# A change to a kernel

A Trainium2 kernel in raw Bass for eight cores. Each change is traced through the code before it is run; then its result is given, and at the end why.

## The inputs

From the reference program:

~~~python
D_MODEL = 2048
BATCH = 4
SEQ = 2048
DEPTH = 1
GRID_W = 64
CTX_LEN = 256
HEAD_DIM = 128
N_Q_HEADS = 12
N_KV_HEADS = 4
Q_PER_KV = N_Q_HEADS // N_KV_HEADS
N_FOURIER_GROUPS = 4
FOURIER_GROUP_DIM = 128
ATTN_WIDTH = N_Q_HEADS * HEAD_DIM
KV_WIDTH = N_KV_HEADS * HEAD_DIM
FOURIER_WIDTH = N_FOURIER_GROUPS * FOURIER_GROUP_DIM
IN_WIDTH = ATTN_WIDTH + 2 * KV_WIDTH + FOURIER_WIDTH
MIX_WIDTH = ATTN_WIDTH + FOURIER_WIDTH
D_FF = 4 * D_MODEL
Q_BLOCK = 128
ROPE_THETA = 10000.0
ROPE_AXIS_DIM = HEAD_DIM // 2
N_MOD = 6
EPS = 1e-6
kernel_name = "hybrid_gqa_fourier_dit_prefix_layer"
def setup_inputs(seed: int = 0) -> dict:
    key = jax.random.key(seed)
    ks = jax.random.split(key, 16)
    f32 = jnp.float32
    n = lambda k, shape, s: jax.random.normal(k, shape, f32) * s
    return {
        "x": n(ks[0], (BATCH, SEQ, D_MODEL), 1.0),
        "c": n(ks[1], (BATCH, D_MODEL), 1.0),
        "ctx": n(ks[2], (BATCH, CTX_LEN, D_MODEL), 1.0),
        "c_ctx": n(ks[3], (D_MODEL,), 1.0),
        "w_ada": n(ks[4], (DEPTH, D_MODEL, N_MOD * D_MODEL), D_MODEL ** -0.5),
        "b_ada": n(ks[5], (DEPTH, N_MOD * D_MODEL), 0.02),
        "norm1_g": 1.0 + n(ks[6], (DEPTH, D_MODEL), 0.02),
        "w_in": n(ks[7], (DEPTH, D_MODEL, IN_WIDTH), D_MODEL ** -0.5),
        "q_norm_g": 1.0 + n(ks[8], (DEPTH, HEAD_DIM), 0.02),
        "k_norm_g": 1.0 + n(ks[9], (DEPTH, HEAD_DIM), 0.02),
        "w_fourier": n(ks[10], (DEPTH, N_FOURIER_GROUPS, FOURIER_GROUP_DIM, FOURIER_GROUP_DIM), FOURIER_GROUP_DIM ** -0.5),
        "w_out": n(ks[11], (DEPTH, MIX_WIDTH, D_MODEL), MIX_WIDTH ** -0.5),
        "norm2_g": 1.0 + n(ks[12], (DEPTH, D_MODEL), 0.02),
        "w_mlp1": n(ks[13], (DEPTH, D_MODEL, D_FF), D_MODEL ** -0.5),
        "w_mlp2": n(ks[14], (DEPTH, D_FF, D_MODEL), D_FF ** -0.5),
        "final_norm_g": 1.0 + n(ks[15], (D_MODEL,), 0.02),
    }
~~~

## The kernel

This version passes the check below. Parts that the changes do not touch are left out, as marked.

~~~python
import numpy as np
from contextlib import ExitStack
import concourse.bass as bass
import concourse.mybir as mybir
from concourse.bass_utils import run_bass_kernel_spmd
F32 = mybir.dt.float32
BF16 = mybir.dt.bfloat16
ALU = mybir.AluOpType
AF = mybir.ActivationFunctionType
AX = mybir.AxisListType
D = 2048
SEQ = 2048
# ... lines 13 to 20 left out
NKEY = 2304
KB = 1024
ARENA_BYTES = 207 * KB + 768
SCALE = float(HD) ** -0.5
GH = NQH // NKV
NT = 18
NB = 16
NPAIR = 9
NUNIT = 32
# ... lines 30 to 51 stand in the diff
    for hq in range(2):
        for g in range(4):
            out += [('f', hq, g, c) for c in range(4)] + [('x', hq, g, 0)] + [('s', hq, g, c) for c in range(4)]
            out += [('o', hq, g, 0), ('o', hq, g, 1)]
    return out
# ... lines 57 to 63 stand in the diff
            plan[k].append(('back', NQK - 3 + (k - 4) // 2))
        if k in (2, 5):
            plan[k].append(('vb', k // 4))
        if k == 28:
            plan[k].append(('gt', 0))
        if k == 100:
# ... lines 70 to 79 stand in the diff
        elif hold:
            hold = 0
        elif not ended and k >= 36:
            if i4 == len(four):
                plan[k].append(('fetch',))
                ended = True
            else:
                f = four[i4]
                plan[k].append(('four',) + f)
                is_open = not ((f[0] == 'w' and f[2] == 3) or f[0] == 'x' or (f[0] == 's' and f[3] == 3) or (f[0] == 'o' and f[3] == 1))
                i4 += 1
# ... lines 91 to 97 stand in the diff
        for it in items:
            row.append((it, t6, t7))
            if it[0] in ('back', 'flip') or (it[0] == 'four' and ((it[1] == 'w' and it[3] == 3) or it[1] == 'x' or (it[1] == 's' and it[4] == 3) or (it[1] == 'o' and it[4] == 1))):
                t6 += 1
            if it[0] == 'vb' or (it[0] == 'ada' and it[1] in ('row', 'sel', 'add')):
                t7 += 1
        out.append(row)
    return out, t6, t7
def build_program():
# ... lines 107 to 115 left out
    bgate_d = din("bgate", [128, 2, D])
# ... lines 117 to 127 left out
    selr_d = din("selr", [128, 4, 128])
# ... lines 129 to 135 left out
    with ExitStack() as st:
        arena = st.enter_context(nc.sbuf_tensor("arena", [128, ARENA_BYTES // 4], F32))
        psum = st.enter_context(nc.psum_tensor("psum", [128, 4096], F32))
        def AV(off, nbytes, dt=F32):
            off, nbytes = int(off), int(nbytes)
            assert off % 4 == 0 and nbytes % 4 == 0 and off + nbytes <= ARENA_BYTES, (off, nbytes)
            a = arena[:, off // 4:(off + nbytes) // 4]
            if dt == BF16:
                a = a.bitcast(BF16)
            return a
        def PS(bank):
            return psum[:, bank * 512:(bank + 1) * 512]
# ... lines 148 to 150 left out
        ident = AV(o, 256, BF16); o += 256
        qkg = AV(o, 2048).rearrange("p (a n) -> p a n", a=4); o += 2048
        g1col = AV(o, 64); o += 64
        g2col = AV(o, 64); o += 64
        ccol_t = AV(o, 128); o += 128
        STP = AV(o, 1024, BF16).rearrange("p (k m) -> p k m", k=16); o += 1024
        bcol = AV(o, 384).rearrange("p (m k) -> p m k", m=6); o += 384
        sel8 = AV(o, 32); o += 32
        modcol = AV(o, 768).rearrange("p (m j r) -> p m j r", m=6, j=16); o += 768
# ... lines 160 to 165 stand in the diff
        WB = [AV(base, 16 * KB, BF16).rearrange("p (k n) -> p k n", k=16), AV(base + 16 * KB, 16 * KB, BF16).rearrange("p (k n) -> p k n", k=16)]
        QT0 = base + 32 * KB
        KT0 = QT0 + 24 * KB
        V0 = KT0 + 18 * KB
        VW = 130
        P0 = V0 + 18.5 * KB
        H0 = P0 + 16 * KB
        T0 = H0 + 72 * KB
        qT = AV(QT0, 24 * KB, BF16).rearrange("p (h n) -> p h n", h=NQH)
        kT = AV(KT0, 18 * KB, BF16).rearrange("p (h n) -> p h n", h=NKV)
        V1 = AV(V0, 18 * NKV * VW * 2, BF16).rearrange("p (c h d) -> p c h d", c=18, h=NKV)
        PQ = AV(P0, 8 * KB, BF16).rearrange("p (v c n) -> p v c n", v=2, c=4)
        hT = AV(H0, 72 * KB, BF16).rearrange("p (t k n) -> p t k n", t=NT, k=16)
        XT = [AV(QT0 + i * 8 * KB, 8 * KB) for i in range(4)]
        XN = [AV(o_, 4 * KB, BF16) for o_ in (QT0 + 32 * KB, QT0 + 36 * KB, P0, P0 + 4 * KB)]
        JUNK1 = AV(T0 + 16 * KB, 4 * KB, BF16)
        MODROW1 = AV(QT0 + 40 * KB, 2 * KB)
        VT = [AV(QT0 + ((i + 4) % 8) * 4 * KB, 4 * KB, BF16).rearrange("p (k n) -> p k n", k=16) for i in range(8)]
# ... lines 184 to 190 stand in the diff
        KROW = AV(P0 + 13 * KB, KB, BF16)
        ONE2 = AV(T0 + 20 * KB, 512, BF16).rearrange("p (a n) -> p a n", a=2)
        sgn = AV(T0 + 20 * KB + 512, 4)
        EXT = AV(P0 + 12 * KB, KB, BF16)[0:1, :]
        UFX = AV(QT0 + 38 * KB, 2 * KB)[0:1, :]
        MODROWK = AV(P0 + 14 * KB, 2 * KB)
        VROW = MODROWK
        SQ = AV(T0, 2 * KB)
        RA = [AV(T0 + 2 * KB + i * 2 * KB, 2 * KB) for i in range(2)]
# ... lines 200 to 211 left out
        MODROW2 = AV(H0 + 65 * KB, 2 * KB)
        SELR = AV(H0 + 67 * KB, 2 * KB).rearrange("p (j n) -> p j n", j=4)
# ... lines 214 to 216 left out
        assert E0 + 12 * KB <= P0
        WOF = AV(H0 + 32 * KB, 16 * KB, BF16).rearrange("p (k n) -> p k n", k=16)
        GT1 = AV(T0 + 4 * KB, 8 * KB)
        GT2 = AV(T0 + 12 * KB, 8 * KB)
# ... lines 221 to 229 left out
        FGB = AV(base, 8 * KB)
        JH = AV(base + 8 * KB, 4 * KB, BF16)
        def st3(n):
            return (n % 32) * 3
        def st12(u):
            return 96 + (u % 13) * 12
        def col(c):
            return stat[:, c:c + 1]
        x3 = lambda ap: ap.rearrange("p (h d) -> p h d", h=4)
        x5 = lambda ap: ap.rearrange("p (h a f d) -> p h a f d", h=4, a=2, f=2)
        def sem(name):
            return st.enter_context(nc.semaphore(name))
        l_cc, l_cst, l_ident, l_qkg = sem('l_cc'), sem('l_cst'), sem('l_ident'), sem('l_qkg')
# ... lines 243 to 249 stand in the diff
        l_gt = [sem('l_gt%d' % i) for i in range(2)]
        l_acc = [sem('l_acc%d' % i) for i in range(8)]
        l_w2 = [sem('l_w2s%d' % i) for i in range(2)]
        l_fg, s_out = sem('l_fg'), sem('s_out')
        d_init, a_silu = sem('d_init'), sem('a_silu')
        a_xst, d_xn, p_xfl, d_xev = sem('a_xst'), sem('d_xn'), sem('p_xfl'), sem('d_xev')
        p_ada1, d_mrow, p_sel, d_modc, d_gs = sem('p_ada1'), sem('d_mrow'), sem('p_sel'), sem('d_modc'), sem('d_gs')
        p_v, a_vev = sem('p_v'), sem('a_vev')
        d_fold, p_u, a_uf, d_pq = sem('d_fold'), sem('p_u'), sem('a_uf'), sem('d_pq')
        d_shb, p_shk, d_krow, p_shp, d_ub = sem('d_shb'), sem('p_shk'), sem('d_krow'), sem('p_shp'), sem('d_ub')
        d_sh, a_sh = sem('d_sh'), sem('a_sh')
        p_qk, a_qst, d_qred, a_ra, d_qrb, d_qcos, d_qctx = (sem('p_qk'), sem('a_qst'), sem('d_qred'), sem('a_ra'), sem('d_qrb'), sem('d_qcos'), sem('d_qctx'))
# ... lines 262 to 268 stand in the diff
        a_fs, d_fst, d_fin = sem('a_fs'), sem('d_fst'), sem('d_fin')
        PLAN, N6, N7 = attention_plan()
        SHIFT_TICKS = (15, 16, 17)
        U_TICKS = (1, 2, 4)
        WU_XN = (6, 9, 12, 14)
        FP = ((0, 2), (1, 3), (4, 6), (5, 7))
        UF_DONE = (2, 3, 5, 6)
        ACT_KC = (1, 3, 5, 7, 9, 11)
        DVE_KC = (0, 2, 4, 6, 8, 10, 12, 13, 14, 15)
        K4_TICKS = [0] * 6 + [2 if t % 3 == 0 else 1 for t in range(6, NT)]
        def ada1_need(m, p):
            return 16 * ((0 if m == 1 else (3, 3, 2)[p % 3]) + p // 3 + 1)
        def bank_u(n):
            return (18 + n) % 4
        def bank_qk(u):
            return (26 + u) % 4
# ... lines 285 to 291 stand in the diff
            return 16 * (t // 4 + 1)
        def pe_modulation(e, m, kc, bank, slots, p):
            for jb in range(4):
                ins = e.matmul(PS(bank)[32 * jb:32 * jb + 32, :], lhsT=STP[:, kc, :], rhs=slots[p % len(slots)][:, kc % 2, jb * 512:(jb + 1) * 512],
                               start=kc == 0, stop=kc == 15, skip_group_check=True)
            return ins
        def pe_select(e, bank, row):
            for q in range(4):
                ins = e.matmul(PS(bank)[:, q * 8:(q + 1) * 8], lhsT=row[:, q * 128:(q + 1) * 128], rhs=sel8, start=True, stop=True)
# ... lines 301 to 320 left out
        def pe_tokens(e):
            e.wait_ge(a_silu, 1)
# ... lines 323 to 350 left out
        def pe_project_u(e, i, n):
# ... lines 352 to 356 left out
            elif n % 2 == 0:
# ... lines 358 to 381 left out
        def pe_adk(e, tick):
# ... lines 383 to 390 left out
            elif tick == 17:
# ... lines 392 to 400 left out
        def pe_shift_row(e, bank, slot, done):
            for k in range(16):
                ins = e.matmul(PS(bank), lhsT=SHB[:, k, :], rhs=WB[slot][:, k, :], start=k == 0, stop=k == 15)
            ins.then_inc(done, 1)
# ... lines 405 to 428 left out
        def pe_qk(e):
            pe_k_first(e)
            tick = 0
            for u, (t, cb) in enumerate(QKU):
                if u < 4:
                    continue
                slot = (0, 1, 0, 1)[0 if cb == 3 else cb + 1]
                if cb < 3 and t == 0:
                    e.wait_ge(l_wb[slot], (80, 48, 96)[cb])
# ... lines 438 to 440 left out
                e.wait_ge(a_ra, u - 3)
                pe_qk_unit(e, u, t, slot, cb < 3)
                if cb == 3:
# ... lines 444 to 448 left out
                for _ in range(K4_TICKS[t] if cb == 3 else 1 if cb == 0 and t >= 1 else 0):
                    pe_adk(e, tick)
                    tick += 1
                if cb == 2 and t == 6:
# ... lines 453 to 455 left out
                    pe_shift_row(e, 7, 0, p_vp)
        def pe_scores(e, k):
# ... lines 458 to 460 left out
            if k == 0:
                e.wait_ge(a_ra, NQK - 2)
                e.wait_ge(a_qev, NT + 1)
            if k == 1:
                e.wait_ge(a_ra, NQK)
                e.wait_ge(a_qev, NQK - 3)
            if k >= 2:
                e.wait_ge(a_pt, k - 1)
            if pr == 0 and qt >= 5:
                e.wait_ge(d_b6, qt - 4)
# ... lines 471 to 475 left out
        def pe_values(e, k):
# ... lines 477 to 479 left out
            if pr == 0 and ui >= 2:
                e.wait_ge(d_on, 2 * (ui - 1))
            if k == 8:
                e.wait_ge(d_b7, 2)
            for i in range(2):
                ch = pr * 2 + i
                for g in range(GH):
                    ins = e.matmul(PS(4 + ui % 2)[:, g * 129:(g + 1) * 129], lhsT=PT[k % 4][:, i, g * 128:(g + 1) * 128], rhs=V1[:, ch, kh, 0:129],
                                   start=ch == 0 and g == 0, stop=ch == 17, skip_group_check=True)
# ... lines 489 to 499 stand in the diff
            elif what == 'sel':
                e.wait_ge(d_b7, t7)
                pe_select(e, 7, MODROW2).then_inc(p_b7, 1)
# ... lines 503 to 509 stand in the diff
                    e.wait_ge(d_b6, t6)
                    e.wait_ge(l_four, 48)
                ins = e.matmul(PS(6)[:, g * 128:(g + 1) * 128], lhsT=(cc_t, sc_t)[x], rhs=wf_t[:, g, :], start=True, stop=True)
                if g == 3:
                    ins.then_inc(p_b6, 1)
            elif what in ('f', 's'):
                a = 0 if what == 'f' else 1
                if c == 0:
                    e.wait_ge(d_b6, t6)
                    e.wait_ge(l_ft, 16)
                ins = e.matmul(PS(6), lhsT=PQ[:, a, c, g * 128:(g + 1) * 128], rhs=FT[:, c, a, x * 512:(x + 1) * 512], start=c == 0, stop=c == 3 and a == 1)
                if c == 3 and a == 1:
                    ins.then_inc(p_b6, 1)
            elif what == 'x':
                e.wait_ge(l_alt, 16)
                e.matmul(PS(6), lhsT=EXT[:, g * 128:(g + 1) * 128], rhs=ALT[:, x * 512:(x + 1) * 512], start=False, stop=True).then_inc(p_b6, 1)
            else:
                if c == 0:
                    e.wait_ge(d_b6, t6)
                ab = ABT[(x * 4 + g) % 2]
                ins = e.matmul(PS(6), lhsT=wcs[:, 4 * c + g, :], rhs=ab[:, c, :], start=c == 0, stop=c == 1)
                if c == 1:
                    ins.then_inc(p_b6, 1)
        def pe_attention(e):
            pe_scores(e, 0)
            pe_scores(e, 1)
            for k in range(NSTEP):
                if k + 2 < NSTEP:
                    pe_scores(e, k + 2)
                pe_values(e, k)
                for it, t6, t7 in PLAN[k]:
                    if it[0] == 'back':
                        if it[1] == NQK - 3:
                            e.wait_ge(a_qev, NQK - 3)
                        else:
                            e.wait_ge(d_b6, t6)
                        pe_qk_flip(e, it[1], 6).then_inc(p_b6, 1)
                    elif it[0] == 'vb':
                        e.wait_ge(d_vrow, 1)
                        e.wait_ge(l_selr, 16)
                        if t7:
                            e.wait_ge(d_b7, t7)
                        e.matmul(PS(7), lhsT=SELR[:, it[1], :], rhs=VROW, start=True, stop=True).then_inc(p_b7, 1)
                    elif it[0] == 'ada':
                        pe_ada2(e, it[1], it[2], it[3], t7)
                    elif it[0] == 'four':
                        pe_fourier(e, it[1], it[2], it[3], it[4], t6)
                    elif it[0] == 'flip':
                        e.wait_ge(d_b6, t6)
                        e.wait_ge(d_on, 2 * it[1] + 2)
                        for g in range(GH):
                            ins = e.transpose(out=PSB(6)[:, g * 128:(g + 1) * 128], in_=ON[it[1] % 2][:, g * 128:(g + 1) * 128], identity=ident)
                        ins.then_inc(p_b6, 1)
        def pe_n2flip(e, g, kps):
            for kp in kps:
                bank = 4 + kp % 4
                if g == 0 and kp < 4:
                    if kp == 0:
                        e.wait_ge(d_on, 2 * NUNIT)
                        e.wait_ge(d_b7, N7)
# ... lines 570 to 579 left out
        def pe_output(e):
            e.wait_ge(d_b6, N6)
            for cb in range(4):
                wv, ws, need = ((WOF, l_wof, 16), (WB[1], l_wb[1], 112), (WB[0], l_wb[0], 80), (WB[1], l_wb[1], 128))[cb]
                for t in range(8):
                    n = cb * 8 + t
# ... lines 586 to 592 left out
                    if cb == 3 and t == 5:
                        pe_n2flip(e, 0, range(0, 4))
                    if cb == 3 and t == 6:
# ... lines 596 to 615 left out
        def pe_mlp_down(e, idx, bs, t, cp):
            js = [(b, j) for b in bs for j in range(4)]
            b0 = 4 + (idx % 2) * 2
            for n, (b, j) in enumerate(js):
# ... lines 620 to 622 left out
                for ci in range(2):
                    cb = cp * 2 + ci
# ... lines 625 to 629 left out
                    ins = e.matmul(PS(b0 + ci), lhsT=A2T[b % 2][:, j, t * 128:(t + 1) * 128], rhs=W2C[b % 2][j][:, cb * 512:(cb + 1) * 512],
# ... lines 631 to 651 left out
        def act_root(e, src, c, k, chain, junk):
            e.activation(out=junk, in_=src, func=AF.Square, accum_out=col(c)).then_inc(chain, 1)
            e.wait_ge(chain, 3 * k + 1)
            e.activation(out=col(c + 1), in_=col(c), func=AF.Ln, scale=1.0 / D, bias=EPS).then_inc(chain, 1)
            e.wait_ge(chain, 3 * k + 2)
            e.activation(out=col(c + 2), in_=col(c + 1), func=AF.Exp, scale=-0.5).then_inc(chain, 1)
        def act_norm_x(e, t):
            e.wait_ge(l_xt[t % 4], xt_done(t))
            act_root(e, XT[t % 4], st3(t), t, a_xst, JUNK1)
        def act_v(e, t):
            e.wait_ge(p_v, t + 1)
            e.copy(out=V1[:, t, :, 0:128], in_=PS(t % 4).rearrange("p (h d) -> p h d", h=NKV)).then_inc(a_vev, 1)
        def act_tokens(e):
# ... lines 665 to 670 stand in the diff
            for t in range(NT):
                for n in norm_ahead(t):
                    act_norm_x(e, n)
                if t >= 1:
                    act_v(e, t - 1)
            act_v(e, NT - 1)
        def act_shift(e, kc):
            v = hT[:, 0:8, kc, :]
            e.activation(out=v, in_=v, func=AF.Identity, bias=modcol[:, 0, kc, 0:1], scale=1.0).then_inc(a_sh, 1)
# ... lines 680 to 691 left out
        def act_qk_scale(e, u):
# ... lines 693 to 700 left out
            ins.then_inc(a_ra, 1)
        def act_qk(e):
            for u, (t, cb) in enumerate(QKU):
# ... lines 704 to 729 left out
            act_qk_scale(e, NQK - 1)
        def act_attention(e):
            for k in range(NSTEP):
# ... lines 733 to 736 left out
                src = psum[:, b0 * 512:(b0 + 2) * 512].rearrange("p (c n) -> p c n", c=2)[:, :, 0:GH * 128]
                e.activation(out=PT[k % 4], in_=src, func=AF.Exp, scale=SCALE).then_inc(a_pt, 1)
# ... lines 739 to 745 left out
        def act_output(e):
            e.wait_ge(d_b7, N7)
# ... lines 748 to 768 left out
        def act_mlp(e):
# ... lines 770 to 782 left out
            for t in range(8):
                c, c2 = st3(58 + 2 * t), st3(59 + 2 * t)
                for cp in range(2):
                    hs = slice(cp * 1024, (cp + 1) * 1024)
# ... lines 787 to 794 left out
        def dve_norm_x(e, t):
# ... lines 796 to 799 left out
            e.tensor_scalar(out=XN[t % 4], in0=XT[t % 4], scalar1=col(c + 2), scalar2=None, op0=ALU.mult).then_inc(d_xn, 1)
        def dve_flip_x(e, t, b0):
            k = 1 if t >= 16 else 0
            for half in range(2):
                e.wait_ge(p_xfl, 2 * t + half + 1)
                e.tensor_tensor(out=hT[:, t, half * 8:(half + 1) * 8, :], in0=PSB(b0 + half).rearrange("p (k n) -> p k n", k=8),
                                in1=gs[:, k, half * 8:(half + 1) * 8].unsqueeze(2).to_broadcast([128, 8, 128]), op=ALU.mult).then_inc(d_xev, 1)
        def dve_columns(e, m, bank, done):
            e.tensor_tensor(out=modcol[:, m].rearrange("p (j q) r -> p q j r", q=4), in0=PS(bank)[:, 0:32].rearrange("p (q j r) -> p q j r", q=4, j=4),
                            in1=bcol[:, m].rearrange("p (j q) -> p q j", q=4).unsqueeze(3).to_broadcast([128, 4, 4, 2]), op=ALU.add).then_inc(done, 1)
        def dve_gs(e, k, m, r, gcol):
            e.scalar_tensor_tensor(out=gs[:, k, :], in0=modcol[:, m, :, r], scalar=1.0, in1=gcol, op0=ALU.add, op1=ALU.mult).then_inc(d_gs, 1)
        def dve_tokens(e):
# ... lines 813 to 819 left out
            e.scalar_tensor_tensor(out=sgn, in0=ident[:, 1:2], scalar=-1.0, in1=ident[:, 33:34], op0=ALU.mult, op1=ALU.subtract).then_inc(d_init, 1)
# ... lines 821 to 839 left out
        def dve_fold(e, i):
            t = (i // 4) * 8 + i % 4
            e.scalar_tensor_tensor(out=VT[i], in0=hT[:, t + 4], scalar=fcol[:, 16:17],
                                   in1=hT[:, t], op0=ALU.mult, op1=ALU.add).then_inc(d_fold, 1)
        def dve_shift(e, kc):
            v = hT[:, 0:8, kc, :]
            e.tensor_scalar(out=v, in0=v, scalar1=modcol[:, 0, kc, 0:1], scalar2=None, op0=ALU.add).then_inc(d_sh, 1)
        def dve_fourier_input(e):
# ... lines 848 to 851 left out
            for c, (n_, m_) in enumerate(FP):
# ... lines 853 to 858 left out
                for v in range(2):
                    ucur = UF[2] if v == 1 and c % 2 == 0 else UF[c % 2]
                    e.scalar_tensor_tensor(out=PQ[:, v, c, :], in0=PS(bank), scalar=fcol[:, c * 4 + v:c * 4 + v + 1], in1=ucur,
                                           op0=ALU.mult, op1=ALU.add).then_inc(d_pq, 1)
                if c == 0:
                    e.tensor_copy(out=UFX, in_=PS(bank)[0:1, :]).then_inc(d_pq, 1)
        def dve_k_first(e):
# ... lines 866 to 880 left out
            e.scalar_tensor_tensor(out=KROW, in0=KHI, scalar=sgn, in1=PS(6), op0=ALU.mult, op1=ALU.add).then_inc(d_krow, 1)
            e.tensor_copy(out=SHB, in_=modcol[:, 0, :, 0:1].to_broadcast([128, 16, 128])).then_inc(d_shb, 1)
        def dve_qk_two(e, u):
            t, cb = QKU[u]
            ra, rb, xb = RA[u % 2], RB[u % 2], XB[u % 3]
            e.wait_ge(a_ra, u + 1)
            if t < 16:
# ... lines 888 to 893 left out
                for f in range(2):
                    e.tensor_tensor(out=x5(rb)[:, :, :, f, :], in0=x5(ra)[:, :, :, 1 - f, :], in1=sin4[:, :, f, :].unsqueeze(1).to_broadcast([128, 4, 2, 32]),
                                    op=ALU.mult).then_inc(d_qrb, 1)
                e.wait_ge(d_qrb, 2 * r + 2)
                e.tensor_tensor(out=x3(ra), in0=x3(ra), in1=rope[:, 0, :].unsqueeze(1).to_broadcast([128, 4, 128]), op=ALU.mult).then_inc(d_qcos, 1)
            else:
                e.wait_ge(p_qfl, u - 2)
                e.wait_ge(l_qkg, 16)
                e.tensor_tensor(out=x3(xb), in0=x3(ra), in1=qkg[:, 2, :].unsqueeze(1).to_broadcast([128, 4, 128]), op=ALU.mult).then_inc(d_qctx, 1)
        def dve_qk(e):
            dve_k_first(e)
            tick = 0
            for u, (t, cb) in enumerate(QKU):
                c = st12(u)
                e.wait_ge(a_qst, 3 * u + 1)
                e.tensor_reduce(out=stat[:, c:c + 4], in_=x3(SQ), axis=AX.X, op=ALU.add).then_inc(d_qred, 1)
# ... lines 910 to 913 left out
                if u == 2:
                    e.wait_ge(p_shp, 1)
                    e.wait_ge(d_pq, 9)
                    for c in range(4):
                        e.scalar_tensor_tensor(out=PQ[:, 0, c, :], in0=PS(7), scalar=fcol[:, c * 4 + 3:c * 4 + 4], in1=PQ[:, 0, c, :],
                                               op0=ALU.mult, op1=ALU.add).then_inc(d_ub, 1)
                    e.scalar_tensor_tensor(out=EXT, in0=PS(7)[0:1, :], scalar=fcol[0:1, 17:18], in1=UFX, op0=ALU.mult, op1=ALU.add).then_inc(d_ub, 1)
                for _ in range(K4_TICKS[t] if cb == 3 else 1 if cb == 0 and t >= 1 else 0):
# ... lines 922 to 928 left out
                if cb == 0 and t == 5:
                    e.wait_ge(d_modc, 3)
                    dve_gs(e, 2, 4, 0, g2col)
                    e.tensor_tensor(out=dcol, in0=modcol[:, 0, :, 1], in1=modcol[:, 0, :, 0], op=ALU.subtract).then_inc(d_shb, 1)
                    e.wait_ge(p_shp, 1)
                    e.memset(SHB, 0.0).then_inc(d_shb, 1)
                    e.wait_ge(d_shb, 6)
                    e.tensor_copy(out=SHB[:, :, 0:1], in_=modcol[:, 0, :, 0:1]).then_inc(d_shb, 1)
                    e.tensor_copy(out=SHB[:, :, 32:33], in_=dcol.unsqueeze(2)).then_inc(d_shb, 1)
                if cb == 2 and t == 6:
                    e.wait_ge(p_vp, 1)
                    e.tensor_copy(out=VROW, in_=PS(7)).then_inc(d_vrow, 1)
            dve_qk_two(e, NQK - 1)
        def dve_attention(e):
            for k in range(NSTEP):
                for it, t6, t7 in PLAN[k]:
                    if it[0] == 'back':
                        tv, cv = QKU[it[1]]
                        e.wait_ge(p_b6, t6 + 1)
                        e.tensor_copy(out=qT[:, cv * 4:(cv + 1) * 4, tv * 128:(tv + 1) * 128],
                                      in_=PSB(6)[:, 0:512].rearrange("p (h n) -> p h n", h=4)).then_inc(d_b6, 1)
                    elif it[0] == 'vb':
                        e.wait_ge(p_b7, t7 + 1)
                        if it[1] == 0:
                            e.tensor_copy(out=RV, in_=PS(7)).then_inc(d_b7, 1)
                        else:
                            for t in (16, 17):
                                ins = e.tensor_tensor(out=V1[:, t, :, 0:128], in0=V1[:, t, :, 0:128], in1=PS(7).rearrange("p (h d) -> p h d", h=NKV), op=ALU.add)
                            ins.then_inc(d_b7, 1)
# ... lines 958 to 973 stand in the diff
                            e.wait_ge(p_b6, t6 + 1)
                            e.tensor_copy(out=wcs[:, x * 4:(x + 1) * 4, :], in_=PS(6).rearrange("p (g d) -> p g d", g=4)).then_inc(d_b6, 1)
                        if what == 'x' or (what == 's' and c == 3):
                            e.wait_ge(p_b6, t6 + 1)
                            e.tensor_copy(out=ABT[(x * 4 + g) % 2][:, 0 if what == 'x' else 1, :], in_=PS(6)).then_inc(d_b6, 1)
                        if what == 'o' and c == 1:
                            e.wait_ge(p_b6, t6 + 1)
                            e.tensor_copy(out=mixT[:, 12 + g, x * 512:(x + 1) * 512], in_=PS(6)).then_inc(d_b6, 1)
                    elif it[0] == 'flip':
                        qt, kh = divmod(it[1], NKV)
                        e.wait_ge(p_b6, t6 + 1)
                        e.tensor_copy(out=mixT[:, kh * GH:(kh + 1) * GH, qt * 128:(qt + 1) * 128],
                                      in_=PSB(6)[:, 0:GH * 128].rearrange("p (g n) -> p g n", g=GH)).then_inc(d_b6, 1)
                    elif it[0] == 'norm':
                        ui = it[1]
# ... lines 989 to 991 left out
                        e.reciprocal(out=stat[:, c:c + 3].unsqueeze(2), in_=o3[:, :, 128:129]).then_inc(d_on, 1)
                        e.wait_ge(d_on, 2 * ui + 1)
                        if ui == 0:
                            e.wait_ge(d_b7, 1)
                        for g in range(GH):
                            ins = e.scalar_tensor_tensor(out=ON[ui % 2][:, g * 128:(g + 1) * 128], in0=o3[:, g, 0:128], scalar=col(c + g),
                                                         in1=RV[:, kh * 128:(kh + 1) * 128], op0=ALU.mult, op1=ALU.add)
                        ins.then_inc(d_on, 1)
        def dve_n2flip(e, g, kps):
            for kp in kps:
                kc = kp * 2
                e.wait_ge(p_n2, 8 * g + kp + 1)
                e.tensor_scalar(out=h2T[:, kc, g * 512:(g + 1) * 512], in0=PSB(4 + kp % 4)[:, 0:512], scalar1=gs[:, 2, kc:kc + 1],
                                scalar2=modcol[:, 3, kc, 0:1], op0=ALU.mult, op1=ALU.add).then_inc(d_n2e, 1)
        def dve_n2x(e, t):
            e.wait_ge(a_n2, 3 * t + 3)
            e.tensor_scalar(out=XN2[t % 4], in0=ACC[t], scalar1=col(st3(50 + t) + 2), scalar2=None, op0=ALU.mult).then_inc(d_n2x, 1)
        def dve_output(e):
            e.wait_ge(d_b7, N7)
            for cb in range(4):
                ca = slice(cb * 512, (cb + 1) * 512)
                for t in range(8):
                    n = cb * 8 + t
# ... lines 1015 to 1017 left out
                    e.tensor_tensor(out=TMPE[n % 4], in0=PS(n % 3), in1=GT1[:, ca], op=ALU.mult).then_inc(d_oacc, 1)
                    e.wait_ge(d_oacc, 2 * n + 1)
                    if cb == 0:
                        e.wait_ge(l_acc[t], 16)
                    e.tensor_tensor(out=ACC[t][:, ca], in0=ACC[t][:, ca], in1=TMPE[n % 4], op=ALU.add).then_inc(d_oacc, 1)
                    if cb == 3:
# ... lines 1024 to 1031 left out
        def dve_down(e, idx, t, cp):
            b0 = 4 + (idx % 2) * 2
            for ci in range(2):
                cb = cp * 2 + ci
                ca = slice(cb * 512, (cb + 1) * 512)
# ... lines 1037 to 1041 left out
                e.tensor_tensor(out=ACC[t][:, ca], in0=PS(b0 + ci), in1=ACC[t][:, ca], op=ALU.add).then_inc(d_bacc, 1)
        def dve_finish(e, t):
# ... lines 1044 to 1047 left out
            for h in range(2):
                hs = slice(h * 1024, (h + 1) * 1024)
                e.scalar_tensor_tensor(out=ACC[t][:, hs], in0=ACC[t][:, hs], scalar=col(c + 2), in1=FGB[:, hs], op0=ALU.mult, op1=ALU.mult).then_inc(d_fin, 1)
        def dve_mlp(e):
# ... lines 1052 to 1055 left out
            for t in range(8):
# ... lines 1057 to 1060 left out
                e.tensor_tensor(out=col(c), in0=col(c2), in1=col(c2 + 1), op=ALU.add).then_inc(d_fst, 1)
# ... lines 1062 to 1064 left out
        def pool_w(e, s, src):
            e.dma_start(out=WB[s], in_=src.rearrange("(k p) n -> p k n", p=128)).then_inc(l_wb[s], 16)
        def pool_ada(e, m, p, slot, done):
            e.dma_start(out=slot, in_=w_ada[p * 256:p * 256 + 256, m * D:(m + 1) * D].rearrange("(a p) n -> p a n", p=128)).then_inc(done, 16)
        def pool_tokens(e):
            e.dma_start(out=ident, in_=ident_d[:, :]).then_inc(l_ident, 16)
            for p in range(8):
                if p >= 3:
                    e.wait_ge(p_ada1, p - 2)
                pool_ada(e, 1, p, ADA1[p % 3], l_ada[p % 3])
# ... lines 1075 to 1078 left out
            for p in range(8):
# ... lines 1080 to 1085 left out
                pool_ada(e, 0, p, ADA1[p % 3], l_ada[p % 3])
        def pool_gains(e, u):
            if u < NQK and QKU[u][0] < 16:
# ... lines 1089 to 1092 left out
                e.tensor_tensor(out=ROPE[r % 7], in0=ROPE[r % 7], in1=qkg[:, gi:gi + 2, :], op=ALU.mult).then_inc(g_rope, 1)
        def pool_xb(e, u):
            if QKU[u][0] < 16:
                e.wait_ge(d_qcos, rope_no(u) + 1)
                if u >= 3:
                    e.wait_ge(p_qfl, u - 2)
                e.tensor_tensor(out=XB[u % 3], in0=RA[u % 2], in1=RB[u % 2], op=ALU.add).then_inc(g_xb, 1)
        def pool_qk(e):
            for p in range(3):
                e.wait_ge(p_u, (3, 7, 8)[p])
                pool_ada(e, 4, p, ADAK[p], l_adk[p])
            tick = 0
            for u, (t, cb) in enumerate(QKU):
# ... lines 1106 to 1113 left out
                    pool_w(e, 1, w_in[:, 0:512])
                for _ in range(K4_TICKS[t] if cb == 3 else 0):
                    p = tick // 2
                    if tick % 2 and p + 3 < 8:
                        e.wait_ge(p_adk, p + 1)
                        pool_ada(e, 4, p + 3, ADAK[p % 3], l_adk[p % 3])
                    tick += 1
                if u == NT - 1:
                    e.wait_ge(p_qk, NT)
# ... lines 1123 to 1132 stand in the diff
                if t == 7 and cb == 1:
# ... lines 1134 to 1150 stand in the diff
        def pool_w2(e, b):
            r0 = b * 512
            if b % 2 == 0:
                e.dma_start(out=W2S0, in_=w2[r0:r0 + 512, :].rearrange("(a p) n -> p a n", p=128)).then_inc(l_w2[0], 16)
                e.wait_ge(l_w2[0], 16 * (b // 2 + 1))
            else:
                e.dma_start(out=W2S1, in_=w2[r0:r0 + 384, :].rearrange("(a p) n -> p a n", p=128)).then_inc(l_w2[1], 16)
                e.dma_start(out=W2C[1][3], in_=w2[r0 + 384:r0 + 512, :]).then_inc(l_w2[1], 16)
                e.wait_ge(l_w2[1], 32 * (b // 2 + 1))
# ... lines 1160 to 1167 stand in the diff
            pool_w2(e, 0)
            e.wait_ge(p_o, 16)
            pool_w(e, 1, w_out[:, 1536:2048])
            e.wait_ge(p_o, 24)
            pool_w(e, 0, w1[:, 0:512])
            e.wait_ge(p_o, 32)
            pool_w(e, 1, w1[:, 512:1024])
            e.wait_ge(d_oacc, 64)
            e.wait_ge(a_n2, 22)
# ... lines 1177 to 1183 left out
        def sp_x(e, t):
            src = x_own[t * 128:(t + 1) * 128, :] if t < 8 else x_oth[(t - 8) * 128:(t - 7) * 128, :] if t < 16 else ctx_in[(t - 16) * 128:(t - 15) * 128, :]
            if t >= 4:
                e.wait_ge(d_xn, t - 3)
            e.dma_start(out=XT[t % 4], in_=src).then_inc(l_xt[t % 4], 16)
        def sp_tokens(e):
            e.dma_start(out=ccol_t, in_=ccol[:, :]).then_inc(l_cc, 16)
# ... lines 1191 to 1206 left out
        def sp_rope(e):
            e.wait_ge(p_ada1, 16)
            for u in range(NQK):
                t = QKU[u][0]
                if t < 16:
                    r = rope_no(u)
                    if r >= 7:
                        e.wait_ge(d_qcos, r - 6)
                    if r == 22:
                        e.wait_ge(p_qk, NT)
                        e.dma_start(out=SELR, in_=selr_d[:, :, :]).then_inc(l_selr, 16)
                        e.dma_start(out=cc_t, in_=cc_d[:, :]).then_inc(l_four, 16)
                        e.dma_start(out=sc_t, in_=sc_d[:, :]).then_inc(l_four, 16)
                        e.dma_start(out=wf_t, in_=wf_d.rearrange("g c d -> c g d")).then_inc(l_four, 16)
                    e.dma_start(out=ROPE[r % 7], in_=rope_d[t * 128:(t + 1) * 128, :, :]).then_inc(l_rope[r % 7], 16)
# ... lines 1222 to 1229 stand in the diff
                        e.wait_ge(p_b6, t6)
                        for t in range(2):
                            e.dma_start(out=ACC[t], in_=x_own[t * 128:(t + 1) * 128, :]).then_inc(l_acc[t], 16)
            e.wait_ge(p_pv, NSTEP)
            for t in range(2, 8):
                e.dma_start(out=ACC[t], in_=x_own[t * 128:(t + 1) * 128, :]).then_inc(l_acc[t], 16)
        def sp_mlp(e):
            e.wait_ge(p_a, 8 * (NB - 1))
            e.dma_start(out=FGB, in_=fg_d[:, :]).then_inc(l_fg, 16)
            for t in range(8):
                for h in range(2):
                    hs = slice(h * 1024, (h + 1) * 1024)
# ... lines 1242 to 1282 left out
def _order(half):
    cls = []
    for q in range(2):
        n = np.arange(q, 512, 2)
        m = np.where(n == 0, 512, 1024 - n)
        cls.append(np.concatenate([n, m, n + 1024, m + 1024]))
# ... lines 1289 to 1292 left out
def _consts():
# ... lines 1294 to 1297 left out
    row = (t // 64).astype(np.float64)
    col = (t % 64).astype(np.float64)
    inv = 10000.0 ** (-np.arange(0, 64, 2, dtype=np.float64) / 64.0)
    ar = row[:, None] * inv[None, :]
# ... lines 1302 to 1306 left out
    for half in range(2):
        own, oth = _order(half)
        orders.append((own, oth))
# ... lines 1310 to 1315 left out
        dft.append(np.stack([tc, ts], axis=1).astype(f))
        alts.append(np.where(k % 2 == 1, 0.0, np.where(k % 4 == 0, 1.0, -1.0)).astype(f).reshape(1, NOWN))
# ... lines 1318 to 1324 left out
        fold[:, 16] = sg
        fold[:, 17] = 1.0 + sg
        folds.append(fold)
    c = np.arange(128, dtype=np.int64)
    angc = 2.0 * np.pi * ((c[:, None] * c[None, :]) % 128).astype(np.float64) / 128
    cc = (np.cos(angc) / 512.0).astype(f)
    sc = (-np.sin(angc) / 512.0).astype(f)
    sel8 = np.zeros((128, 8), f)
    selr = np.zeros((128, 4, 128), f)
# ... lines 1334 to 1340 stand in the diff
def _in_maps(x, c, ctx, c_ctx, w_ada, b_ada, norm1_g, w_in, q_norm_g, k_norm_g, w_fourier,
             w_out, norm2_g, w_mlp1, w_mlp2, final_norm_g):
    K = _consts()
    f = np.float32
    A = lambda a: np.ascontiguousarray(np.asarray(a, dtype=f))
    x, c, ctx, c_ctx = A(x), A(c), A(ctx), A(c_ctx)
    b6 = A(b_ada[0]).reshape(6, D)
    swap = np.arange(128).reshape(2, 2, 32)[:, ::-1, :].reshape(128)
    qg, kg = A(q_norm_g[0]), A(k_norm_g[0])
    gains = np.stack([qg, qg[swap], kg, kg[swap]], axis=0)
    shared = dict(
# ... lines 1352 to 1357 left out
        ident=K['ident'], sel8=K['sel8'], selr=K['selr'], dft_cc=K['cc'], dft_sc=K['sc'],
    )
    maps = []
    for core in range(8):
# ... lines 1362 to 1367 left out
        m.update(
# ... lines 1369 to 1371 left out
        maps.append(m)
# ... lines 1373 to 1384 left out
~~~

## The check

Each version is built for the chip and then run in the instruction-level simulator with its race detector on. The run must end, and the outputs must be finite and agree with the reference within bounds. A version can fail by a data race, a semaphore race, a deadlock, NaN or inf, wrong values, a read of memory that it has not written, or a refusal by the build. The simulator fills memory that was never written with NaN and refuses most reads of bytes that still belong to an earlier tile.

## Change 1, to the kernel above

~~~diff
--- before.py
+++ after.py
@@ -30,22 +30,17 @@
 NSTEP = NUNIT * NPAIR
 NQK = 42
 QKU = [(t, 3) for t in range(NT)] + [(t, cb) for cb in range(3) for t in range(8)]
-ADAORD = (2, 3, 5)
-NADA = 73
+STREAM = [(m, p) for p in range(8) for m in (2, 3)] + [(5, p) for p in range(8)]
 def rope_no(u):
     return u if u < 16 else u - 2
 def pool_adds(u):
     return u + 1 if u < 16 else 16 if u < 18 else u - 1
 def ada_ticks():
-    out = []
-    for m in ADAORD:
-        out += [('mm', m, kc) for kc in range(16)] + [('row', m, 0)]
-        if m == 3:
-            out += [('sel', m, 0)]
-        else:
-            for jb in range(4):
-                out += [('bc', m, jb), ('add', m, jb)]
-            out += [('nil', m, 0)]
+    out = {30 + 6 * kc: ('mm', 3, kc) for kc in range(16)}
+    out[124], out[127] = ('row', 3, 0), ('sel', 3, 0)
+    for m, k in ((2, 140), (5, 262)):
+        for jb in range(4):
+            out[k + 3 * jb], out[k + 3 * jb + 1] = ('bc', m, jb), ('add', m, jb)
     return out
 def four_ticks():
     out = [('w', n, g, 0) for n in range(2) for g in range(4)]
@@ -57,7 +52,7 @@
 def attention_plan():
     ada, four = ada_ticks(), four_ticks()
     plan = [[] for _ in range(NSTEP)]
-    flips, hold, ia, i4, is_open, ended = [], 0, 0, 0, False, False
+    flips, hold, i4, is_open, ended = [], 0, 0, False, False
     for k in range(NSTEP):
         ui, pr = divmod(k, NPAIR)
         if k in (4, 6, 8):
@@ -70,10 +65,8 @@
             plan[k].append(('gt', 1))
         if pr == 2 and ui > 0:
             flips.append(ui - 1)
-        if k >= 16 and (k - 15) * NADA // (NSTEP - 16) > (k - 16) * NADA // (NSTEP - 16):
-            if ia < len(ada):
-                plan[k].append(('ada',) + ada[ia])
-                ia += 1
+        if k in ada:
+            plan[k].append(('ada',) + ada[k])
         elif flips and not is_open:
             plan[k].append(('flip', flips.pop(0)))
             hold = 1
@@ -91,7 +84,7 @@
         if pr == NPAIR - 1:
             plan[k].append(('norm', ui))
     plan[-1].append(('flip', NUNIT - 1))
-    assert ended and ia == len(ada) and not flips
+    assert ended and not flips
     t6, t7, out = 0, 0, []
     for items in plan:
         row = []
@@ -160,6 +153,7 @@
         gs = AV(o, 192).rearrange("p (k j) -> p k j", k=3); o += 192
         stat = AV(o, 1408); o += 1408
         fcol = AV(o, 72); o += 72
+        csil = AV(o, 64); o += 64
         dcol = AV(o, 64); o += 64
         assert o <= 6.5 * KB
         base = 6.5 * KB
@@ -184,7 +178,8 @@
         UF = [AV(QT0 + 32 * KB + i * 2 * KB, 2 * KB) for i in range(3)]
         ADA1 = [AV(o_, 8 * KB, BF16).rearrange("p (a n) -> p a n", a=2) for o_ in (T0, T0 + 8 * KB, P0 + 8 * KB)]
         ADAK = [AV(QT0 + i * 8 * KB, 8 * KB, BF16).rearrange("p (a n) -> p a n", a=2) for i in (2, 0, 1)]
-        ADA2 = [AV(base + i * 8 * KB, 8 * KB, BF16).rearrange("p (a n) -> p a n", a=2) for i in range(4)]
+        ADA2 = [AV(base + i * 8 * KB, 8 * KB, BF16).rearrange("p (a n) -> p a n", a=2) for i in (2, 3, 0)]
+        MSUM = AV(base + 8 * KB, 8 * KB)
         SHB = AV(P0 + 8 * KB, 4 * KB, BF16).rearrange("p (k n) -> p k n", k=16)
         RV = AV(T0, 2 * KB)
         KHI = AV(QT0 + 32 * KB, KB, BF16)
@@ -243,7 +238,7 @@
         l_xt = [sem('l_xt%d' % i) for i in range(4)]
         l_ada = [sem('l_ada%d' % i) for i in range(3)]
         l_adk = [sem('l_adk%d' % i) for i in range(3)]
-        l_adb = [sem('l_adb%d' % i) for i in range(4)]
+        l_adb = [sem('l_adb%d' % i) for i in range(3)]
         l_wb = [sem('l_wb%d' % i) for i in range(2)]
         l_rope = [sem('l_rope%d' % i) for i in range(7)]
         l_ft, l_alt, l_four, l_selr, l_wof = sem('l_ft'), sem('l_alt'), sem('l_four'), sem('l_selr'), sem('l_wof')
@@ -262,7 +257,7 @@
         g_rope, g_xb, p_qfl, a_qev = sem('g_rope'), sem('g_xb'), sem('p_qfl'), sem('a_qev')
         p_adk, p_vp, d_vrow = sem('p_adk'), sem('p_vp'), sem('d_vrow')
         p_s, a_pt, p_pv, d_on = sem('p_s'), sem('a_pt'), sem('p_pv'), sem('d_on')
-        p_b6, d_b6, p_b7, d_b7, p_adb = sem('p_b6'), sem('d_b6'), sem('p_b7'), sem('d_b7'), sem('p_adb')
+        p_b6, d_b6, p_b7, d_b7, p_adb, g_sum = sem('p_b6'), sem('d_b6'), sem('p_b7'), sem('d_b7'), sem('p_adb'), sem('g_sum')
         p_o, d_oacc = sem('p_o'), sem('d_oacc')
         a_n2, d_n2x, p_n2, d_n2e, a_n2e = sem('a_n2'), sem('d_n2x'), sem('p_n2'), sem('d_n2e'), sem('a_n2e')
         p_a, a_a2, p_b, d_bacc, g_w2 = sem('p_a'), sem('a_a2'), sem('p_b'), sem('d_bacc'), sem('g_w2')
@@ -285,7 +280,7 @@
         def a_item(b, j, tg):
             return 8 * b + (4 * tg + j if b == 0 else 2 * j + tg)
         def b7_full(m, a):
-            return {2: 3 + a, 3: 7, 5: 8 + a}[m]
+            return {3: 3, 2: 4 + a, 5: 8 + a}[m]
         def norm_ahead(t):
             return (t + 3,) if t < 6 else (9, 10) if t == 6 else (t + 4,) if t + 4 < NT else ()
         def xt_done(t):
@@ -489,11 +484,11 @@
             ins.then_inc(p_pv, 1)
         def pe_ada2(e, what, m, a, t7):
             if what == 'mm':
-                i = ADAORD.index(m) * 8 + a // 2
+                i = STREAM.index((m, a // 2))
                 if a == 0:
                     e.wait_ge(d_b7, t7)
                 if a % 2 == 0:
-                    e.wait_ge(l_adb[i % 4], 16 * (i // 4 + 1))
+                    e.wait_ge(l_adb[i % 3], 16 * (i // 3 + 1))
                 ins = pe_modulation(e, m, a, 7, ADA2, i)
                 if a % 2:
                     ins.then_inc(p_adb, 1)
@@ -503,7 +498,9 @@
             elif what == 'bc':
                 e.wait_ge(d_b7, t7)
                 e.wait_ge(l_selr, 16)
-                e.matmul(PS(7), lhsT=SELR[:, a, :], rhs=MODROW2, start=True, stop=True).then_inc(p_b7, 1)
+                e.wait_ge(g_sum, 17 if m == 2 else 34)
+                src = MSUM if m == 2 else GT2
+                e.matmul(PS(7), lhsT=SELR[:, 2, :], rhs=src[:, a * 512:(a + 1) * 512], start=True, stop=True).then_inc(p_b7, 1)
         def pe_fourier(e, what, x, g, c, t6):
             if what == 'w':
                 if g == 0:
@@ -665,6 +662,7 @@
             e.wait_ge(l_cc, 16)
             e.wait_ge(d_init, 1)
             e.activation(out=STP[:, :, 0:2], in_=ccol_t.rearrange("p (k r) -> p k r", r=2), func=AF.Silu).then_inc(a_silu, 1)
+            e.activation(out=csil, in_=ccol_t.rearrange("p (k r) -> p k r", r=2)[:, :, 0], func=AF.Silu).then_inc(a_silu, 1)
             act_norm_x(e, 0)
             act_norm_x(e, 1)
             act_norm_x(e, 2)
@@ -958,16 +956,16 @@
                     elif it[0] == 'ada':
                         what, m, a = it[1:]
                         if what == 'row':
-                            e.wait_ge(p_adb, 8 * (ADAORD.index(m) + 1))
+                            e.wait_ge(p_adb, 8)
                             e.tensor_copy(out=MODROW2, in_=PS(7)).then_inc(d_b7, 1)
                         elif what == 'sel':
                             e.wait_ge(p_b7, b7_full(m, a))
                             dve_columns(e, m, 7, d_b7)
                         elif what == 'add':
-                            g = (GT1 if m == 2 else GT2)[:, a * 512:(a + 1) * 512]
+                            ca = slice(a * 512, (a + 1) * 512)
                             e.wait_ge(p_b7, b7_full(m, a))
                             e.wait_ge(l_gt[0 if m == 2 else 1], 16)
-                            e.tensor_tensor(out=g, in0=PS(7), in1=g, op=ALU.add).then_inc(d_b7, 1)
+                            e.tensor_tensor(out=(GT1 if m == 2 else GT2)[:, ca], in0=PS(7), in1=(GT1 if m == 2 else MSUM)[:, ca], op=ALU.add).then_inc(d_b7, 1)
                     elif it[0] == 'four':
                         what, x, g, c = it[1:]
                         if what == 'w' and g == 3:
@@ -1123,10 +1121,6 @@
                     pool_w(e, 0, w_in[:, 512:1024])
                     e.dma_start(out=FT, in_=dft_d.rearrange("(c p) a n -> p c a n", p=128)).then_inc(l_ft, 16)
                     e.dma_start(out=ALT, in_=alt_d[:, :]).then_inc(l_alt, 16)
-                if cb == 2 and t == 6:
-                    e.wait_ge(p_vp, 1)
-                    pool_ada(e, ADAORD[0], 0, ADA2[0], l_adb[0])
-                    pool_ada(e, ADAORD[0], 1, ADA2[1], l_adb[1])
                 if t == 7 and cb == 0:
                     e.wait_ge(p_qk, NT + 8)
                     pool_w(e, 1, w_in[:, 1024:1536])
@@ -1134,17 +1128,43 @@
                     e.wait_ge(p_qk, NT + 16)
                     pool_w(e, 0, w_in[:, 4 * 512:5 * 512])
             pool_xb(e, NQK - 1)
+        def pool_stream(e, i):
+            m, p = STREAM[i]
+            if i == 2:
+                e.wait_ge(p_vp, 1)
+            if i >= 3:
+                mo, po = STREAM[i - 3]
+                if mo == 3:
+                    e.wait_ge(p_adb, po + 1)
+                else:
+                    e.wait_ge(g_sum, 17 * (mo // 5) + 2 * po + 3)
+            pool_ada(e, m, p, ADA2[i % 3], l_adb[i % 3])
+        def pool_sum(e, i):
+            m, p = STREAM[i]
+            acc, done = (MSUM, 0) if m == 2 else (GT2, 17)
+            if p == 0 and m == 5:
+                e.wait_ge(p_b6, 3)
+            if p == 0:
+                e.memset(acc, 0.0).then_inc(g_sum, 1)
+            e.wait_ge(l_adb[i % 3], 16 * (i // 3 + 1))
+            for a in range(2):
+                e.wait_ge(g_sum, done + 2 * p + a + 1)
+                e.scalar_tensor_tensor(out=acc, in0=ADA2[i % 3][:, a, :], scalar=csil[:, 2 * p + a:2 * p + a + 1], in1=acc,
+                                       op0=ALU.mult, op1=ALU.add).then_inc(g_sum, 1)
         def pool_attention(e):
             e.wait_ge(p_qk, NQK)
-            pool_ada(e, ADAORD[0], 2, ADA2[2], l_adb[2])
-            pool_ada(e, ADAORD[0], 3, ADA2[3], l_adb[3])
+            e.wait_ge(a_silu, 2)
+            e.wait_ge(a_ra, NQK)
+            e.wait_ge(d_qcos, NQK - 2)
+            for i in range(3):
+                pool_stream(e, i)
+            for i in range(24):
+                if STREAM[i][0] != 3:
+                    pool_sum(e, i)
+                if i + 3 < 24:
+                    pool_stream(e, i + 3)
             for k in range(NSTEP):
                 for it, t6, t7 in PLAN[k]:
-                    if it[0] == 'ada' and it[1] == 'mm' and it[3] % 2:
-                        i = ADAORD.index(it[2]) * 8 + it[3] // 2
-                        if i + 4 < 24:
-                            e.wait_ge(p_adb, i + 1)
-                            pool_ada(e, ADAORD[(i + 4) // 8], (i + 4) % 8, ADA2[i % 4], l_adb[i % 4])
                     if it[0] == 'fetch':
                         e.wait_ge(p_b6, t6)
                         e.dma_start(out=WOF, in_=w_out[:, 0:512].rearrange("(k p) n -> p k n", p=128)).then_inc(l_wof, 16)
@@ -1160,8 +1180,9 @@
             for j in range(4):
                 e.tensor_tensor(out=W2C[b % 2][j], in0=W2C[b % 2][j], in1=GT2, op=ALU.mult).then_inc(g_w2, 1)
         def pool_mlp(e):
-            e.wait_ge(p_adb, 24)
+            e.wait_ge(g_sum, 34)
             pool_w(e, 1, w_out[:, 512:1024])
+            e.wait_ge(d_b7, N7)
             pool_w(e, 0, w_out[:, 1024:1536])
             e.wait_ge(p_o, 8)
             e.wait_ge(d_b7, N7)
@@ -1222,8 +1243,8 @@
         def sp_attention(e):
             e.wait_ge(d_on, 2 * 3)
             e.dma_start(out=GT1, in_=bgate_d[:, 0, :]).then_inc(l_gt[0], 16)
-            e.wait_ge(d_on, 2 * 11)
-            e.dma_start(out=GT2, in_=bgate_d[:, 1, :]).then_inc(l_gt[1], 16)
+            e.wait_ge(p_b7, b7_full(2, 3))
+            e.dma_start(out=MSUM, in_=bgate_d[:, 1, :]).then_inc(l_gt[1], 16)
             for k in range(NSTEP):
                 for it, t6, t7 in PLAN[k]:
                     if it[0] == 'fetch':
@@ -1334,7 +1355,9 @@
     for j in range(4):
         for r in range(2):
             sel8[32 * j + r, 2 * j + r] = 1.0
-        selr[32 * j, j, :] = 1.0
+        if j < 2:
+            selr[32 * j, j, :] = 1.0
+    selr[:, 2, :] = 1.0
     _CONST_CACHE.update(rope=rope, dft=dft, alt=alts, fold=folds, orders=orders, cc=cc, sc=sc, sel8=sel8, selr=selr, ident=np.eye(128, dtype=f))
     return _CONST_CACHE
 _PROG = {}
~~~

### Trace

1. Hunks in order.
- Constants: `STREAM` replaces `ADAORD`. Indices 0..15 alternate (2,p),(3,p); 16..23 are (5,p). `ada_ticks` becomes a dict keyed by k.
- `attention_plan`: `if k in ada`; the assert loses `ia`.
- `csil`, 64 bytes, joins the constants. `ADA2` has three slots at base+16K, base+24K and base+0; `MSUM` is base+8K..16K.
- Semaphores: `l_adb` has three, `g_sum` is new; `b7_full` is renumbered.
- PE: `mm` for m=3 only; `bc` multiplies `SELR[:, 2, :]` by MSUM or GT2 into bank 7.
- ACT: a second Silu, into csil.
- DVE: `row` waits 8; `add` takes MSUM as its m=5 bias.
- Pool: early loads go; `pool_stream` and `pool_sum` arrive; `pool_mlp` has new waits.
- SP: bgate row 1 goes to MSUM after p_b7 7.
- Consts: selr column block 2 is all ones, block 3 zero.

2. Space. The printed constants: 256+2048+64+64+128+1024+384+32+768+192+1408+72 = 6440; with csil and dcol, 6568. The limit is 6656, so 88 bytes remain if o starts at 0; the start lies in left-out lines 148-150. `assert o <= 6.5 * KB` holds on what is printed.

3. Plan. Do all items fit? Ada ticks are 30,36,..,120, then 124, 127, 140..150 (8 of 11), 262..272 (8 of 11); none collide. `four` has 8+8·11 = 96 items, flips take 31 ticks plus up to 31 holds, and from k=36 there are 252 ticks less 33 ada. That leaves 219 against about 159, so `ended` is reached well before 262. Flip 30 is appended at 281, when nothing is open.

4. Does the dense stretch push a flip past the reuse of `ON[ui % 2]`? Flip ui-2 enters at 9(ui-1)+2, norm ui stands at 9ui+8: 15 ticks of slack. The longest open group is f,f,f,f,x, five ticks. If it opens at 136 it takes 136,137,138,139,142; flip 14, appended at 137, goes at 145, and norm 16 is at 152. Flip 15, appended at 146, goes at 148, before norm 17 at 161. If a group opens at 139 it takes 139,142,145,148,151; flip 15 goes at 152. Plan order is kept, and DVE's own flip item waits `p_b6, t6 + 1` before norm.

5. Bank 7 counts. p_b7: vb gives 1,2; sel 3; bc m=2 gives 4..7; bc m=5 gives 8..11. `{3: 3, 2: 4 + a, 5: 8 + a}` matches. d_b7: vb 1,2; row 3; sel 4; adds 5..8 and 9..12, so N7 = 12. First mm at k=30 waits t7=2; row at 124 waits p_adb 8, given by kc=15 at k=120; sel waits 3; the first bc waits 4. No other item touches bank 7 between 30 and 120.

6. Slots and l_adb. m=3 page p has i=2p+1, and `slots[p % len(slots)]` takes i%3, the slot that `ADA2[i % 3]` loaded. Wait values are 16·(i//3+1): i=1 gives l_adb[1] 16, i=15 gives l_adb[0] 96. Reuse: stream(4) waits p_adb 1; stream(3) waits g_sum 3, reached after page (2,0): memset 1, two sums 3. stream(17) has (2,7): 2·7+3=17, the full m=2 total. stream(18) has (3,7): p_adb 8. stream(19) has (5,0): 17+3=20, and memset 18 plus two sums is 20. stream(23) has (5,4): 28 = 18+10. The last page ends at 18+16=34. All match, and each load waits for its slot's former reader.

7. Pool's own read-after-write. The chain `e.wait_ge(g_sum, done + 2 * p + a + 1)`: p=0,a=0 waits 1 after the memset; p=7,a=1 waits 16; m=5 starts at 18. Every accumulate waits for the former one by semaphore. Operands are all SBUF: bf16 slot, fp32 [128,1] scalar, fp32 in place. The Trainium skill does not say whether this form is barred on that engine.

8. First use of the overlaid bytes. ADA2[0], ADA2[1] are WB[1], last read by the cb=2 projections; `e.wait_ge(p_qk, NQK)` precedes. ADA2[2] and MSUM are WB[0], last read by the shift row; stream(2) waits `p_vp, 1`, and the MSUM memset comes later on Pool. GT2 at T0+12K..20K is now cleared by Pool rather than loaded. Who still reads there? XB and rope tiles may lie there; their layout is left out. Pool holds a_ra 42, d_qcos 40 and p_b6 3, the three back flips. Moreover it cannot reach i=16 before p_adb 7 (stream 16 itself waits on i=13, page (3,6)), given at k=108. PE reaches that after `pe_values(108)` waits d_on 22, the same point that the former GT2 load waited for. That closes it.

9. Deadlock? Pool now spends its time in the stream before the plan loop. PE at k=30 needs page (3,0), i=1, issued without PE progress. Page (3,1), i=3, waits only g_sum 3; page (3,2), i=5, waits g_sum 5. stream(4) needs p_adb 1 from k=36, which depends on i=1 only. At k=140 PE needs g_sum 17: page (2,7), i=14, follows p_adb 6 from k=96. At 262 g_sum 34 depends on Pool alone after p_b6 3. SP waits p_b7 7 near k=149, before its fetch; ACC is needed only in the output phase. No cycle.

10. Values. Load rows are p·256+a·128+partition, so the weight column is 2p+a: `csil[:, 2 * p + a:2 * p + a + 1]`. csil takes r=0 of ccol_t, the batch row that partition 32j of MODROW2 held before. The ones matmul sums all 128 partitions and broadcasts to every row. The slice a·512 agrees with `ca`. vb uses selr blocks 0 and 1 only (2//4, 5//4), still set. fp32 operands sit within 512 columns, one bank. csil is written before use: Pool waits `a_silu, 2`, and PE's wait of 1 is met by the first Silu.

11. MSUM as bias. SP overwrites it after p_b7 7, the last m=2 bc, and PE had waited g_sum 17, so Pool is finished. DVE m=5 add waits l_gt[1] 16. It writes GT2 slice a after bc a has completed (p_b7 8+a); bc a+1 reads another slice and waits d_b7. Pool finished GT2 at 34, which PE waited for.

12. Output phase. WB[1] loads after g_sum 34: every slot reader is done, PE's m=3 reads through p_adb 8. WB[0], covering MSUM and ADA2[2], waits `d_b7, N7`. The removed early loads used only l_adb, so l_wb 112/80/128 are unaffected. The WOF fetch precedes `pool_mlp` on Pool.

13. Weighing. No fault follows from a step. The riskiest access is Pool's clearing and accumulating of GT2 in the old working area, closed by `e.wait_ge(d_qcos, NQK - 2)`, `e.wait_ge(p_b6, 3)` and the p_adb chain through d_on 22. What remains open is operand legality on Pool and the hidden layout lines. The forecast is a pass.

Verdict before the run: it passes the check (chance of passing: 82 in 100).

### Result

The version was refused by the build.

~~~text
ValueError: I-16463: Engine Pool is invalid for TensorScalarPtr instruction. Must be DVE. A scalar_tensor_tensor runs only on the Vector engine (DVE), and the compiler refuses the program. Use nc.vector.scalar_tensor_tensor
  line 1291, in build_program: @block.gpsimd
  line 1295, in _: pool_attention(e)
  line 1163, in pool_attention: pool_sum(e, i)
  line 1152, in pool_sum: e.scalar_tensor_tensor(out=acc, in0=ADA2[i % 3][:, a, :], scalar=csil[:, 2 * p + a:2 * p + a + 1], in1=acc,
~~~

## Trying a fix

The message refuses `e.scalar_tensor_tensor(out=acc, in0=ADA2[i % 3][:, a, :], ...)` in `pool_sum`: I-16463 says that Pool is invalid for a TensorScalarPtr instruction and that this form runs only on DVE. Change 1 added that line and reaches it through `@block.gpsimd` and `pool_attention`. Steps 7 and 13 left operand legality open but found no fault. The other printed uses of the form are in DVE functions. A repair that keeps the 32 weighted accumulations on Pool has to do without `scalar_tensor_tensor`. `pool_w2` already runs `tensor_tensor` there with a bf16 tile, the fp32 `GT2` and a bf16 output in place. So each page can be multiplied in place by the two broadcast columns of `csil`, then added to `acc` half by half. The new product needs a semaphore wait before the adds, because Pool order alone does not order its cores.

~~~diff
--- before.py
+++ after.py
@@ -259,4 +259,5 @@
         p_s, a_pt, p_pv, d_on = sem('p_s'), sem('a_pt'), sem('p_pv'), sem('d_on')
         p_b6, d_b6, p_b7, d_b7, p_adb, g_sum = sem('p_b6'), sem('d_b6'), sem('p_b7'), sem('d_b7'), sem('p_adb'), sem('g_sum')
+        g_mul = sem('g_mul')
         p_o, d_oacc = sem('p_o'), sem('d_oacc')
         a_n2, d_n2x, p_n2, d_n2e, a_n2e = sem('a_n2'), sem('d_n2x'), sem('p_n2'), sem('d_n2e'), sem('a_n2e')
@@ -1148,8 +1149,10 @@
                 e.memset(acc, 0.0).then_inc(g_sum, 1)
             e.wait_ge(l_adb[i % 3], 16 * (i // 3 + 1))
+            e.tensor_tensor(out=ADA2[i % 3], in0=ADA2[i % 3], in1=csil[:, 2 * p:2 * p + 2].unsqueeze(2).to_broadcast([128, 2, D]),
+                            op=ALU.mult).then_inc(g_mul, 1)
+            e.wait_ge(g_mul, (0 if m == 2 else 8) + p + 1)
             for a in range(2):
                 e.wait_ge(g_sum, done + 2 * p + a + 1)
-                e.scalar_tensor_tensor(out=acc, in0=ADA2[i % 3][:, a, :], scalar=csil[:, 2 * p + a:2 * p + a + 1], in1=acc,
-                                       op0=ALU.mult, op1=ALU.add).then_inc(g_sum, 1)
+                e.tensor_tensor(out=acc, in0=ADA2[i % 3][:, a, :], in1=acc, op=ALU.add).then_inc(g_sum, 1)
         def pool_attention(e):
             e.wait_ge(p_qk, NQK)
~~~

Both new instructions are `tensor_tensor`, which Pool already runs here. `g_mul` rises once per page, to 8 after m=2 and 16 after m=5, matching its waits. The `g_sum` totals stay 17 and 34, and a slot is reloaded only after both adds, hence after its product. The arena does not grow. New risks are one more semaphore, the broadcast operand on Pool and bf16 rounding of the products, which should stay small. Overlays in left-out layout lines could hide a second fault. Chance of passing: 77 in 100.

The patched version passed the check.

The run confirms that the build accepts both `tensor_tensor` forms on Pool and that the values stay within bounds; the patched version was not run on a chip. The patch cures the fault and keeps the sums on Pool. It gives up the fused form: each of the 16 pages takes one product, rounded to bf16 in place, before its two adds. The try's dtypes for `pool_w2` rest on left-out lines, because the definition of `W2C` is not printed. "Pool order alone does not order its cores" does not explain the new wait: each core reads back only partitions that it wrote itself.

## Why change 1 failed

The deciding rule comes from the build's message: a `scalar_tensor_tensor` runs only on the Vector engine, whatever its operands and waits. Before the change the `mm`, `row` and `bc` items formed the m=2 and m=5 rows on TensorE and DVE, and the printed Pool arithmetic was all `tensor_tensor`, so the rule was never met.

On a chip. The build refuses this version, so no program exists and nothing reaches a chip.

The trace in hindsight. Step 7 was the place. It checked the chain of waits around the accumulate and listed the operands as "all SBUF", but left open whether the instruction form is legal on Pool. Step 13 named operand legality as open again, yet the forecast stood at a pass with 82.

The printed code offered a warning, though no proof. Every printed `scalar_tensor_tensor` of the passing kernel stands in a function whose name begins with `dve_`, while the Pool functions shown compute only with `tensor_tensor`, as in `pool_gains`, `pool_xb` and `pool_w2`. That deserved much more weight than the semaphore counts, whose recount holds: 17 for m=2, 34 in all. The patched version kept those counts and passed.

One sentence of step 9 was also false, though harmless: "g_sum 34 depends on Pool alone after p_b6 3". Before those sums Pool also waits `p_adb` 7 in `pool_stream(e, 16)` and `p_adb` 8 in `pool_stream(e, 18)`, which TensorE gives at k=108 and k=120. Both come before k=262, so no cycle follows.

Step 13 also chose the clearing of `GT2` as the riskiest access. The patched version still clears and accumulates `GT2` on Pool behind the same waits, and the check found no fault there; the form of the new instruction was the real risk.

To carry over. When a change moves arithmetic to another engine, check each instruction form against that engine as well as its operands; a `scalar_tensor_tensor` is refused on Pool and belongs on the Vector engine, or has to be split into forms that Pool accepts.
